# A change to a kernel

A Trainium2 kernel in Tile. Each change is traced through the code before it is run; then its result is given, and at the end why.

## The inputs

From the reference program:

~~~python
D_MODEL = 1024
BATCH = 1
SEQ = 512
DEPTH = 1
DEC_BATCH = 1
DEC_SEQ = 1024
PAST_LEN = 128
N_MEM = 256
MIX_WIDTH = D_MODEL
RET_WIDTH = MIX_WIDTH // 2
RET_HEADS = 4
RET_HEAD_DIM = RET_WIDTH // RET_HEADS
RET_CHUNK = 128
SGU_WIDTH = MIX_WIDTH - RET_WIDTH
SGU_GROUPS = 4
SGU_GROUP_DIM = SGU_WIDTH // SGU_GROUPS
SGU_CHUNK = 128
XA_HEADS = 4
XA_HEAD_DIM = D_MODEL // XA_HEADS
D_FF = ((-(-8 * D_MODEL // 3)) + 255) // 256 * 256
W_IN_COLS = 4 * RET_WIDTH + 2 * SGU_WIDTH
ROPE_BASE = 10000.0
EPS = 1e-6
N_NORMS = 7
NORM_PRE_MIX, NORM_POST_MIX, NORM_PRE_XA, NORM_POST_XA, NORM_MEM, NORM_PRE_FFN, NORM_POST_FFN = range(N_NORMS)
kernel_name = "hybrid_retention_sgu_encoder"
_drawn_inputs = setup_inputs
def setup_inputs(seed: int = 0) -> dict:
    key = jax.random.key(seed)
    ks = jax.random.split(key, 20)
    nrm = jax.random.normal
    f32 = jnp.float32
    base_lg = jnp.log(1.0 - 2.0 ** (-5.0 - jnp.arange(RET_HEADS, dtype=f32)))
    return {
        "x_prompt": nrm(ks[0], (BATCH, SEQ, D_MODEL), f32),
        "x_sample": nrm(ks[1], (DEC_BATCH, DEC_SEQ, D_MODEL), f32),
        "mem_prompt": nrm(ks[2], (BATCH, N_MEM, D_MODEL), f32),
        "mem_sample": nrm(ks[3], (DEC_BATCH, N_MEM, D_MODEL), f32),
        "norm_w": 1.0 + 0.05 * nrm(ks[4], (DEPTH, N_NORMS, D_MODEL), f32),
        "w_in": nrm(ks[5], (DEPTH, D_MODEL, W_IN_COLS), f32) * D_MODEL ** -0.5,
        "ret_log_gamma": base_lg[None, None, :] * jnp.exp(0.1 * nrm(ks[6], (DEPTH, 2, RET_HEADS), f32)),
        "ret_gn_w": 1.0 + 0.05 * nrm(ks[7], (DEPTH, RET_WIDTH), f32),
        "sgu_norm_w": 1.0 + 0.05 * nrm(ks[8], (DEPTH, SGU_WIDTH), f32),
        "sgu_w": nrm(ks[9], (DEPTH, SGU_GROUPS, SGU_CHUNK, SGU_CHUNK), f32) * SGU_CHUNK ** -0.5,
        "sgu_b": 1.0 + 0.1 * nrm(ks[10], (DEPTH, SGU_GROUPS, SGU_CHUNK), f32),
        "w_out": nrm(ks[11], (DEPTH, MIX_WIDTH, D_MODEL), f32) * MIX_WIDTH ** -0.5,
        "xa_wq": nrm(ks[12], (DEPTH, D_MODEL, D_MODEL), f32) * D_MODEL ** -0.5,
        "xa_wkv": nrm(ks[13], (DEPTH, D_MODEL, 2 * D_MODEL), f32) * D_MODEL ** -0.5,
        "xa_wo": nrm(ks[14], (DEPTH, D_MODEL, D_MODEL), f32) * D_MODEL ** -0.5,
        "ffn_w_gu": nrm(ks[15], (DEPTH, D_MODEL, 2 * D_FF), f32) * D_MODEL ** -0.5,
        "ffn_w_down": nrm(ks[16], (DEPTH, D_FF, D_MODEL), f32) * D_FF ** -0.5,
    }
def setup_inputs(seed=0):
    import zlib
    import numpy as np
    out = dict(_drawn_inputs(seed))
    spreads = {}
    factors = {}
    for name, (base, spread) in spreads.items():
        noise = np.random.default_rng([zlib.crc32(name.encode()), seed]).standard_normal(out[name].shape)
        drawn = base * np.exp(spread * noise) if base else spread * noise
        out[name] = __import__('jax').numpy.asarray(drawn.astype(out[name].dtype))
    for name, factor in factors.items():
        out[name] = (out[name] * factor).astype(out[name].dtype)
    return out
~~~

## The kernel

This version passes the check below.

~~~python
import math
from collections import deque
from contextlib import ExitStack
import numpy as np
import concourse.bass as bass
from concourse import mybir
from concourse.masks import make_identity
from concourse._compat import with_exitstack
F32 = mybir.dt.float32
F32R = mybir.dt.float32r
AF = mybir.ActivationFunctionType
ALU = mybir.AluOpType
AX = mybir.AxisListType
P = 128
D = 1024
KT = D // P
NT = 12
SEQS = ((0, 4), (4, 8))
NF = 22
EPS = 1e-6
NP = 11
HALF = 3 * P
PRE_MIX, POST_MIX, PRE_XA, POST_XA, MEM, PRE_FFN, POST_FFN = range(7)
S_RET = 128.0 ** -0.5
S_XA = 256.0 ** -0.5
C_COS, C_SIN, C_P1, C_P2, C_COL = 0, 512, 1536, 1664, 1792
C_W = 1796
S_GN, S_SB, S_NW, S_W = 0, 4, 8, 8 + 7 * KT
class Part:
    def __init__(self, tiles):
        self.tiles = tiles
        self.units = [t[:, i * D : (i + 1) * D] for t in tiles for i in range(3)]
        self.free_ = deque(self.units)
    def alloc(self):
        u = self.free_.popleft()
        u_owner[id(u)] = (self, u)
        return u
u_owner = {}
def free(*units):
    for u in units:
        u_owner.pop(id(u))[0].free_.append(u)
class Ring:
    def __init__(self, slots):
        self.slots = slots
        self.i = -1
    def next(self):
        self.i = (self.i + 1) % len(self.slots)
        return self.slots[self.i]
def carve(units, *specs):
    room = [[u, 0] for u in units]
    out = []
    for w, n in specs:
        slots = []
        for _ in range(n):
            r = next(r for r in room if r[1] + w <= D)
            slots.append(r[0][:, r[1] : r[1] + w])
            r[1] += w
        out.append(Ring(slots))
    return out
@with_exitstack
def encoder_kernel(ctx: ExitStack, tc, x, xTp, xTs, mem, memT, norm_w, w_in, lg, small, sgu_nw, sgu_wT,
                   w_out, wq, wk, wv, wo, wgu, wd, cst, out_p, out_s):
    nc = tc.nc
    V, A, G, T = nc.vector, nc.scalar, nc.gpsimd, nc.tensor
    cpool = ctx.enter_context(tc.tile_pool(name="cpool", bufs=1))
    psp = ctx.enter_context(tc.tile_pool(name="psp", bufs=4, space=bass.MemoryType.PSUM))
    dram = ctx.enter_context(tc.tile_pool(name="dram", bufs=1, space=bass.MemoryType.DRAM))
    n_tag = [0]
    def big(tag, dtype):
        n_tag[0] += 1
        return cpool.tile([P, 3 * D], dtype, tag=tag, name=f"{tag}_{n_tag[0]}")
    RA, RB, RC, RX = (Part([big(f"{n}{i}", F32R) for i in range(3)]) for n in ("ra", "rb", "rc", "rx"))
    FA, FB, FC, FD, FE = (Part([big(n, F32)]) for n in ("fa", "fb", "fc", "fd", "fe"))
    def const(shape, name):
        return cpool.tile(shape, F32, tag=name, name=name)
    def mm():
        return psp.tile([P, 512], F32, tag="mm", name="mm")
    def sm():
        return psp.tile([P, 512], F32, tag="sm", name="sm")
    mixT = [dram.tile([P, KT, P], F32, tag=f"mixT{t}", name=f"mixT{t}") for t in range(NT)]
    oT = [dram.tile([P, KT, P], F32, tag=f"oT{b}", name=f"oT{b}") for b in range(NT)]
    x1d = [dram.tile([P, D], F32, tag=f"x1d{t}", name=f"x1d{t}") for t in range(NT)]
    x2d = [dram.tile([P, D], F32, tag=f"x2d{t}", name=f"x2d{t}") for t in range(NT)]
    kTd = [dram.tile([P, 512], F32, tag=f"kTd{t}", name=f"kTd{t}") for t in range(KT)]
    rsd = dram.tile([4, P], F32, tag="rsd", name="rsd")
    vd = [dram.tile([P, D], F32, tag=f"vd{t}", name=f"vd{t}") for t in range(4)]
    ident = const([P, P], "ident")
    make_identity(nc, ident)
    sml = const([P, S_W], "sml")
    lgt = const([P, 8], "lgt")
    neg_half = const([P, NT], "neg_half")
    V.memset(neg_half, -0.5)
    rs_x = const([P, NT], "rs_x")
    rs_xa = const([P, NT], "rs_xa")
    raw = Ring(list(FA.units))
    def nw(n, k):
        return sml[:, S_NW + n * KT + k : S_NW + n * KT + k + 1]
    def f32(ap):
        return ap.bitcast(F32)
    def split(src, hi, lo):
        A.activation(hi, src, AF.Copy)
        V.tensor_tensor(lo, src, f32(hi), op=ALU.subtract)
    def split_scaled(src, sc, hi, lo):
        A.activation(hi, src, AF.Identity, scale=sc)
        V.scalar_tensor_tensor(lo, src, sc, f32(hi), op0=ALU.mult, op1=ALU.subtract)
    def pair(*parts):
        got = []
        for p in parts * 2:
            while p.free_ and len(got) < 2:
                got.append(p.alloc())
        return tuple(got)
    def load_split(src, to):
        r = raw.next()
        nc.sync.dma_start(r, src)
        split(r, *to)
        return tuple(to)
    def mm3(ps, a, b, first, last):
        T.matmul(ps, lhsT=a[0], rhs=b[0], start=first, stop=False)
        T.matmul(ps, lhsT=a[0], rhs=b[1], start=False, stop=False)
        T.matmul(ps, lhsT=a[1], rhs=b[0], start=False, stop=last)
    uid = [0]
    def tiny(w, tag, bufs=4):
        uid[0] += 1
        return cpool.tile([P, w], F32, tag=tag, name=f"{tag}_{uid[0]}", bufs=bufs)
    def rsqrt(out, ms):
        w = out.shape[-1]
        t = tiny(w, f"rq{w}")
        V.tensor_scalar_add(t, ms, EPS)
        G.tensor_tensor(out, t, neg_half[:, :w], op=ALU.pow)
    def rms_of(sums, out):
        t = tiny(1, "rm1")
        V.tensor_scalar(t, sums[:, 0:1], sums[:, 1:2], 1.0 / D, op0=ALU.add, op1=ALU.mult)
        rsqrt(out, t)
    side = []
    def advance():
        for g in list(side):
            if next(g, side) is side:
                side.remove(g)
    def drain():
        while side:
            advance()
    def half(units, k):
        s = slice((k % 2) * 512, (k % 2) * 512 + 512)
        hi, lo = units[k // 2]
        return hi[:, s], lo[:, s]
    def ksl(pair, k):
        s = slice(k * P, (k + 1) * P)
        return pair[0][:, s], pair[1][:, s]
    cB, cC, sinT = FB.units
    cosT = cB[:, 0:512]
    DT = [cB[:, 512 + h * P : 640 + h * P] for h in range(4)]
    swT = cC[:, 0:512]
    snB = cC[:, 512:1024]
    u_units = FC.units + FD.units
    u_t = [u_units[t // 2][:, (t % 2) * 512 : (t % 2) * 512 + 512] for t in range(NT)]
    wk_units = FE.units
    xp, xu, W = [], [], []
    def xTk(k, t):
        if t < 4:
            p, o = xp[k // 2], (k % 2) * 512 + t * P
        else:
            p, o = xu[k], (t - 4) * P
        return p[0][:, o : o + P], p[1][:, o : o + P]
    def load_pairs(src, n):
        out = []
        for i in range(4):
            r = raw.next()
            nc.sync.dma_start(r, src[i])
            hi, lo = pair(RA)
            for j in range(2):
                s = slice(j * 512, (j + 1) * 512)
                split_scaled(r[:, s], nw(n, 2 * i + j), hi[:, s], lo[:, s])
            out.append((hi, lo))
            yield out
    def z_half(ps, t, a):
        for k in range(4 * a, 4 * a + 4):
            mm3(ps, xTk(k, t), half(W, k), k == 0, k == KT - 1)
    nc.sync.dma_start(sml, small)
    steady = raw.slots
    raw.slots = steady + wk_units + u_units
    first = [mm() for _ in range(4)]
    for i in range(4):
        rx, rw = raw.next(), raw.next()
        ux, uw = pair(RA), pair(RX, RC)
        xp.append(ux)
        W.append(uw)
        for j in range(2) if i == 0 else (None,):
            s = slice(0, D) if j is None else slice(j * 512, (j + 1) * 512)
            nc.sync.dma_start(rx[:, s], xTp[i][:, s])
            nc.sync.dma_start(rw[:, s], w_in[0, i][:, s])
        for j in range(2):
            s, k = slice(j * 512, (j + 1) * 512), 2 * i + j
            split_scaled(rx[:, s], nw(PRE_MIX, k), ux[0][:, s], ux[1][:, s])
            split(rw[:, s], uw[0][:, s], uw[1][:, s])
            for t in range(4):
                mm3(first[t], xTk(k, t), half(W, k), k == 0, k == KT - 1)
    ss_x = const([P, NT], "ss_x")
    def x_stats(t0, t1):
        for t in range(t0, t1):
            r = raw.next()
            nc.sync.dma_start(r, x[t])
            A.activation(r, r, AF.Square, accum_out=ss_x[:, t : t + 1])
        s = slice(t0, t1)
        V.tensor_scalar_mul(ss_x[:, s], ss_x[:, s], 1.0 / D)
        rsqrt(rs_x[:, s], ss_x[:, s])
    def u_out(t, ps):
        A.activation(u_t[t], ps, AF.Gelu_apprx_tanh, scale=rs_x[:, t : t + 1])
    x_stats(0, 4)
    raw.slots, raw.i = steady + wk_units, -1
    for t in range(4):
        u_out(t, first[t])
    first = [mm() for _ in range(4)]
    for k in range(KT):
        r = raw.next()
        nc.sync.dma_start(r, xTs[k])
        hi, lo = pair(RB, RC)
        split_scaled(r, nw(PRE_MIX, k), hi, lo)
        xu.append((hi, lo))
        for i in range(4):
            mm3(first[i], xTk(k, 4 + i), half(W, k), k == 0, k == KT - 1)
    x_stats(4, 8)
    for i in range(4):
        u_out(4 + i, first[i])
    x_stats(8, NT)
    raw.slots, raw.i = steady, -1
    nc.sync.dma_start(swT, sgu_wT)
    nc.sync.dma_start(snB, sgu_nw.partition_broadcast(P))
    nc.sync.dma_start(cosT, cst[:, C_COS : C_COS + 512])
    nc.sync.dma_start(sinT, cst[:, C_SIN : C_SIN + 1024])
    nc.sync.dma_start(lgt, lg.partition_broadcast(P))
    colc = const([P, 4], "colc")
    nc.sync.dma_start(colc, cst[:, C_COL : C_COL + 4])
    ss_m = const([P, 4], "ss_m")
    rs_m = const([P, 4], "rs_m")
    def mem_stats():
        for t in range(4):
            r = raw.next()
            nc.sync.dma_start(r, mem[t])
            A.activation(r, r, AF.Square, accum_out=ss_m[:, t : t + 1])
            yield
        V.tensor_scalar_mul(ss_m, ss_m, 1.0 / D)
        rsqrt(rs_m, ss_m)
        nc.sync.dma_start(rsd.rearrange("t p -> p t"), rs_m)
    side.append(mem_stats())
    def chunk_tiles(c, tiles, post):
        if tiles[0] in (0, 8) and c < 5:
            chunk_tiles.pre = [load_split(w_in[c + 1, i], pair(RX, RC, RA)) for i in range(2)]
        for i, t in enumerate(tiles):
            ps = mm()
            z_half(ps, t, 0)
            if t == NT - 1:
                for p in W[0:2]:
                    free(*p)
                if c < 5:
                    chunk_tiles.pre += [load_split(w_in[c + 1, j], pair(RX, RC, RA)) for j in (2, 3)]
            advance()
            z_half(ps, t, 1)
            if t == NT - 1:
                for p in W[2:4]:
                    free(*p)
                W.clear()
                W.extend(chunk_tiles.pre if c < 5 else [])
            g = post(i, t, ps)
            next(g, None)
            advance()
            side.append(g)
    vs_r, so_r = carve(wk_units, (512, 3), (512, 3))
    def post_u(i, t, ps):
        u_out(t, ps)
        yield
    def post_vs(i, t, ps):
        vg = vs_r.next()
        A.activation(vg, ps, AF.Gelu_apprx_tanh, scale=rs_x[:, t : t + 1])
        st = tiny(6, "bn6")
        V.bn_stats(st, vg)
        mv = tiny(2, "bn2")
        V.bn_aggr(mv, st)
        rs = tiny(1, "rs1")
        rsqrt(rs, mv[:, 1:2])
        V.tensor_scalar(vg, vg, mv[:, 0:1], rs, op0=ALU.subtract, op1=ALU.mult)
        G.tensor_tensor(vg, vg, snB, op=ALU.mult)
        yield
        yield
        sp = sm()
        for g in range(4):
            s = slice(g * P, (g + 1) * P)
            T.matmul(sp[:, s], lhsT=swT[:, s], rhs=vg[:, s], start=True, stop=True)
        so = u_t[t]
        for g in range(4):
            s = slice(g * P, (g + 1) * P)
            V.scalar_tensor_tensor(so[:, s], sp[:, s], sml[:, S_SB + g : S_SB + g + 1], so[:, s],
                                   op0=ALU.add, op1=ALU.mult)
        yield
        pt = sm()
        for g in range(4):
            s = slice(g * P, (g + 1) * P)
            T.transpose(pt[:, s], so[:, s], ident)
        m = so_r.next()
        A.activation(m, pt, AF.Copy)
        nc.sync.dma_start(mixT[t][:, 4:8, :], m.rearrange("p (k t) -> p k t", t=P))
    chunk_tiles(0, range(8, NT), post_u)
    chunk_tiles(1, range(NT), post_vs)
    drain()
    pk_units = FC.units + FD.units
    pks = carve(pk_units, (512, 12))[0].slots
    wk_units = FE.units + [cC]
    z_r, t1_r, t2_r, k_r, kf_r, st_r, rf_r, rb_r, m_r = carve(
        wk_units, (384, 3), (256, 3), (256, 2), (P, 2), (2 * P, 2), (P, 2), (P, 1), (P, 2), (P, 2))
    dec = const([P, 6, 4], "dec")
    pp = wk_units[3][:, 0 : 2 * P]
    nc.sync.dma_start(pp, cst[:, C_P1 : C_P1 + 2 * P])
    for h in range(4):
        lf, lb = lgt[:, h : h + 1], lgt[:, 4 + h : 5 + h]
        V.tensor_scalar_mul(DT[h], pp[:, 0:P], lf)
        V.scalar_tensor_tensor(DT[h], pp[:, P : 2 * P], lb, DT[h], op0=ALU.mult, op1=ALU.add)
        A.activation(DT[h], DT[h], AF.Exp)
        V.tensor_scalar_mul(DT[h], DT[h], S_RET)
        for i, l in enumerate((lf, lf, lb, lb)):
            A.activation(dec[:, i, h : h + 1], colc[:, i : i + 1], AF.Exp, scale=l)
    A.activation(dec[:, 4, :], lgt[:, 0:4], AF.Exp, scale=float(P))
    A.activation(dec[:, 5, :], lgt[:, 4:8], AF.Exp, scale=float(P))
    V.tensor_scalar_mul(dec[:, 1:3, :], dec[:, 1:3, :], S_RET)
    def ret_tile(h, c, n, t, ps, pk, rf):
        ef, kfs, kbs, eb, gf, gb = (dec[:, i, h : h + 1] for i in range(6))
        yp, qT, wb, sg = pk
        z = z_r.next()
        V.tensor_scalar_mul(z, ps[:, 0:384], rs_x[:, t : t + 1])
        A.activation(sg, ps[:, 384:512], AF.Silu, scale=rs_x[:, t : t + 1])
        t1, t2 = t1_r.next(), t2_r.next()
        zq = z[:, 0:256].rearrange("p (a s f) -> p s a f", a=2, s=2)
        t2q = t2.rearrange("p (a s f) -> p s a f", a=2, s=2)
        for s in range(2):
            o = c * P + s * 64
            G.tensor_tensor(t2q[:, s], zq[:, 1 - s],
                            sinT[:, o : o + 64].unsqueeze(1).broadcast_to([P, 2, 64]), op=ALU.mult)
        V.tensor_tensor(t1.rearrange("p (a f) -> p a f", f=64),
                        z[:, 0:256].rearrange("p (a f) -> p a f", f=64),
                        cosT[:, c * 64 : c * 64 + 64].unsqueeze(1).broadcast_to([P, 4, 64]), op=ALU.mult)
        V.tensor_tensor(t1, t1, t2, op=ALU.add)
        q, k, v = t1[:, 0:P], t1[:, P : 2 * P], z[:, 256:384]
        yield
        pa = sm()
        T.transpose(pa[:, 0:P], q, ident)
        T.transpose(pa[:, P : 2 * P], k, ident)
        A.activation(qT, pa[:, 0:P], AF.Copy)
        kT = k_r.next()
        A.activation(kT, pa[:, P : 2 * P], AF.Copy)
        kfb = kf_r.next()
        V.tensor_scalar_mul(kfb[:, 0:P], k, kfs)
        V.tensor_scalar_mul(kfb[:, P : 2 * P], k, kbs)
        yield
        T.matmul(pa[:, 256:384], lhsT=kT, rhs=qT, start=True, stop=True)
        sT = st_r.next()
        V.tensor_tensor(sT, pa[:, 256:384], DT[h], op=ALU.mult)
        pb = sm()
        if c > 0:
            T.matmul(pb[:, 256:384], lhsT=qT, rhs=rf, start=True, stop=True)
            T.matmul(pb[:, P : 2 * P], lhsT=kfb[:, P : 2 * P], rhs=v, start=True, stop=True)
            A.activation(wb, pb[:, P : 2 * P], AF.Copy)
        if c < n - 1:
            T.matmul(pb[:, 0:P], lhsT=kfb[:, 0:P], rhs=v, start=True, stop=True)
            if c == 0:
                V.tensor_copy(rf, pb[:, 0:P])
            else:
                V.scalar_tensor_tensor(rf, rf, gf, pb[:, 0:P], op0=ALU.mult, op1=ALU.add)
        yield
        T.matmul(pa[:, 384:512], lhsT=sT, rhs=v, start=True, stop=True)
        A.activation(yp, pa[:, 384:512], AF.Copy)
        if c > 0:
            V.scalar_tensor_tensor(yp, pb[:, 256:384], ef, yp, op0=ALU.mult, op1=ALU.add)
    def ret_back(h, t0, packs, tail):
        yield from tail
        yield
        n = len(packs)
        eb, gb = dec[:, 3, h : h + 1], dec[:, 5, h : h + 1]
        pend = deque()
        def finish():
            t, y = pend.popleft()
            pt = sm()
            T.transpose(pt[:, :P], y, ident)
            m = m_r.next()
            A.activation(m, pt[:, :P], AF.Identity, scale=sml[:, S_GN + h : S_GN + h + 1])
            nc.sync.dma_start(mixT[t][:, h, :], m)
        rb = None
        for c in range(n - 1, -1, -1):
            yp, qT, wb, sg = packs[c]
            if rb is not None:
                pb = sm()
                T.matmul(pb[:, 0:P], lhsT=qT, rhs=rb, start=True, stop=True)
                V.scalar_tensor_tensor(yp, pb[:, 0:P], eb, yp, op0=ALU.mult, op1=ALU.add)
            if c > 0:
                if rb is None:
                    rb = rb_r.next()
                    V.tensor_copy(rb, wb)
                else:
                    V.scalar_tensor_tensor(rb, rb, gb, wb, op0=ALU.mult, op1=ALU.add)
            st = tiny(6, "bn6")
            V.bn_stats(st, yp)
            mv = tiny(2, "bn2")
            V.bn_aggr(mv, st)
            rs = tiny(1, "rs1")
            rsqrt(rs, mv[:, 1:2])
            V.tensor_scalar(yp, yp, mv[:, 0:1], rs, op0=ALU.subtract, op1=ALU.mult)
            V.tensor_tensor(yp, yp, sg, op=ALU.mult)
            pend.append((t0 + c, yp))
            yield
            if len(pend) > 1:
                finish()
        yield
        while pend:
            finish()
    mT = []
    for h in range(4):
        for t0, n in SEQS:
            packs = []
            rf = rf_r.next()
            def post(c, t, ps):
                pk = pks[c if n == 4 else 4 + c if h % 2 == 0 else 11 - c]
                pk = tuple(pk[:, i * P : (i + 1) * P] for i in range(4))
                packs.append(pk)
                g = ret_tile(h, c, n, t, ps, pk, rf)
                return ret_back(h, t0, packs, g) if c == n - 1 else g
            chunk_tiles(2 + h, range(t0, t0 + n), post)
            if h == 3 and t0 == 0:
                for p in xp:
                    free(*p)
                for mT in load_pairs(memT, MEM):
                    pass
    for p in xu:
        free(*p)
    rsrow = sinT[:, 0:512]
    kv_r = Ring([sinT[:, 512:1024], cosT])
    nc.sync.dma_start(rsrow, rsd.rearrange("t p -> (t p)").partition_broadcast(P))
    wvs = [[load_split(wv[0, i], pair(RB)) for i in range(4)]]
    for c in range(2):
        w = wvs[c]
        if c == 0:
            wvs.append([load_split(wv[1, i], pair(RC)) for i in range(4)])
        for t in range(4):
            ps = mm()
            for k in range(KT):
                a = half(mT, k)
                mm3(ps, [q[:, t * P : (t + 1) * P] for q in a], half(w, k), k == 0, k == KT - 1)
                if k % 4 == 3:
                    advance()
            st = kv_r.next()
            A.activation(st, ps, AF.Identity, scale=rs_m[:, t : t + 1])
            nc.sync.dma_start(vd[t][:, c * 512 : c * 512 + 512], st)
        for p in w:
            free(*p)
    w_o = []
    nxt = load_split(wk[0], pair(RB))
    for d in range(KT):
        w = nxt
        if d + 1 < KT:
            nxt = load_split(wk[d + 1], pair(RB))
        w_o.append(load_split(w_out[d], (RX if d < 4 else RC).units[2 * (d % 4) : 2 * (d % 4) + 2]))
        ps = mm()
        for k in range(KT):
            mm3(ps, ksl(w, k), half(mT, k), k == 0, k == KT - 1)
            if k % 4 == 3:
                advance()
        free(*w)
        st = kv_r.next()
        V.tensor_tensor(st, ps, rsrow, op=ALU.mult)
        nc.sync.dma_start(kTd[d], st)
    drain()
    for p in mT:
        free(*p)
    BLOCKS = ((0, 1, 2, 3), (11, 10, 9, 8), (7, 6, 5, 4))
    PAIRS = ((0, 3), (1, 11), (2, 10), (9, 6), (8, 5), (7, 4))
    nb, *yu = FB.units
    y_r, = carve(yu, (512, 4))
    hT = [None] * 3
    def transposed(tiles, n, out, part):
        for kk in range(KT // 2):
            hi, lo = part.units[2 * kk : 2 * kk + 2]
            for j in range(2):
                k = 2 * kk + j
                pt = sm()
                for i, tl in enumerate(tiles):
                    T.transpose(pt[:, i * P : (i + 1) * P], tl[:, k * P : (k + 1) * P], ident)
                s = slice(j * 512, (j + 1) * 512)
                split_scaled(pt, nw(n, k), hi[:, s], lo[:, s])
            out.append((hi, lo))
            yield
    def project(src, w, n_post, res, dst, groups, a_r, xt_r, stat, use, ahead):
        nc.sync.dma_start(nb, norm_w[n_post].partition_broadcast(P))
        order = [t for b in groups for t in b]
        def fetch(t):
            return load_split(src[t].rearrange("p k t -> p (k t)"), a_r.next())
        def post(t, pss, xt, last):
            sq = tiny(2, "sq2")
            ys = [y_r.next(), y_r.next()]
            for i in range(2):
                A.activation(ys[i], pss[i], AF.Square, accum_out=sq[:, i : i + 1])
            rs = tiny(1, "rs1")
            rms_of(sq, rs)
            for i in range(2):
                s = slice(i * 512, i * 512 + 512)
                V.scalar_tensor_tensor(ys[i], pss[i], rs, nb[:, s], op0=ALU.mult, op1=ALU.mult)
                (V if last else G).tensor_tensor(xt[:, s], xt[:, s], ys[i], op=ALU.add)
            nc.sync.dma_start(dst[t], xt)
            sq = tiny(2, "sq2")
            for i in range(2):
                A.activation(ys[i], xt[:, i * 512 : i * 512 + 512], AF.Square, accum_out=sq[:, i : i + 1])
            stat(t, xt, sq)
        nxt = fetch(order[0])
        for bi, blk in enumerate(groups):
            tiles = []
            for t in blk:
                a = nxt
                pos = order.index(t)
                if pos + 1 < NT:
                    nxt = fetch(order[pos + 1])
                pss = [mm(), mm()]
                for k in range(KT):
                    ak = ksl(a, k)
                    for x0, x1, st, sp in ((0, 0, True, False), (0, 1, False, False), (1, 0, False, True)):
                        for i in range(2):
                            T.matmul(pss[i], lhsT=ak[x0], rhs=w[k][x1][:, i * 512 : i * 512 + 512],
                                     start=st and k == 0, stop=sp and k == KT - 1)
                    if pos == NT - 1:
                        if k == 3:
                            ahead()
                    if k % 4 == 3:
                        advance()
                    if k == 3:
                        xt = xt_r.next()
                        nc.sync.dma_start(xt, res[t])
                post(t, pss, xt, t == order[-1])
                tiles.append(xt)
            g = use(bi, tiles)
            next(g)
            side.append(g)
    def stat_xa(t, xt, sq):
        rms_of(sq, rs_xa[:, t : t + 1])
    wqs = []
    def load_wq(h, d):
        wqs.append(load_split(wq[2 * h + d], RX.units[3 * d : 3 * d + 2]))
    def ahead_xa():
        load_wq(0, 0)
        load_wq(0, 1)
    def use_xa(bi, tiles):
        hT[bi] = []
        yield
        yield
        yield from transposed(tiles, PRE_XA, hT[bi], (RA, RB, RC)[bi])
    project(mixT, w_o, POST_MIX, x, x1d, BLOCKS, Ring([(RA.units[8], RB.units[8]), (RX.units[8], RC.units[8])]),
            Ring(FC.units + FD.units), stat_xa, use_xa, ahead_xa)
    e_r, = carve(FE.units[:2], (512, 4))
    o_r = Ring([FE.units[2], FD.units[0]])
    w_o = []
    khs, vhs = [], []
    def load_k(h):
        r = raw.next()
        for d in range(2):
            nc.sync.dma_start(r[:, d * 512 : d * 512 + 512], kTd[2 * h + d])
        u = RX.units[6:8]
        split(r, *u)
        khs.append(u)
    def load_v(h):
        r = raw.next()
        for t in range(4):
            nc.sync.dma_start(r[:, t * 256 : t * 256 + 256], vd[t][:, h * 256 : h * 256 + 256])
        u = RX.units[5], RX.units[8]
        split(r, *u)
        vhs.append(u)
    def q_proj(bi, d, qh, w):
        ps = mm()
        for k in range(KT):
            mm3(ps, ksl(w, k), half(hT[bi], k), k == 0, k == KT - 1)
            if k % 4 == 3:
                advance()
        s = slice(d * 512, d * 512 + 512)
        split(ps, qh[0][:, s], qh[1][:, s])
    def scores(h, bi, qh):
        sq = 0 if bi == 0 else 1
        kh = khs[h]
        es = []
        for i2 in range(2):
            ps = sm()
            for j in range(2):
                i = 2 * i2 + j
                for d in range(2):
                    a = [q[:, d * 512 + i * P : d * 512 + i * P + P] for q in qh]
                    b = [q[:, d * 512 + sq * 256 : d * 512 + sq * 256 + 256] for q in kh]
                    mm3(ps[:, j * 256 : j * 256 + 256], a, b, d == 0, d == 1)
            mx = tiny(2, "mx2")
            V.reduce_max(mx, ps.rearrange("p (j m) -> p j m", j=2), axis=AX.X)
            e = e_r.next()
            sums = tiny(2, "sm2")
            sc = tiny(2, "sc2")
            for j in range(2):
                t = BLOCKS[bi][2 * i2 + j]
                V.tensor_scalar_mul(sc[:, j : j + 1], rs_xa[:, t : t + 1], S_XA)
            nbias = tiny(2, "nb2")
            V.scalar_tensor_tensor(nbias, mx, -1.0, sc, op0=ALU.mult, op1=ALU.mult)
            for j in range(2):
                s = slice(j * 256, j * 256 + 256)
                A.activation(e[:, s], ps[:, s], AF.Exp, scale=sc[:, j : j + 1], bias=nbias[:, j : j + 1],
                             accum_out=sums[:, j : j + 1])
            V.reciprocal(sums, sums)
            for j in range(2):
                s = slice(j * 256, j * 256 + 256)
                V.tensor_scalar_mul(e[:, s], e[:, s], sums[:, j : j + 1])
            es.append(e)
        return es
    def weights_T(es):
        for m in range(2):
            pt = sm()
            for i in range(4):
                o = (i % 2) * 256 + m * P
                T.transpose(pt[:, i * P : (i + 1) * P], es[i // 2][:, o : o + P], ident)
            s = slice(m * 512, m * 512 + 512)
            split(pt, pT[0][:, s], pT[1][:, s])
    def values(h, bi):
        sq = 0 if bi == 0 else 1
        o = o_r.next().rearrange("p (t d q) -> p t d q", t=4, d=2)
        for d in range(2):
            ps = mm()
            for m in range(2):
                vo = (2 * sq + m) * 256 + d * P
                mm3(ps, [q[:, vo : vo + P] for q in vhs[h]],
                    [q[:, m * 512 : m * 512 + 512] for q in pT], m == 0, m == 1)
            A.activation(o[:, :, d, :], ps.rearrange("p (t q) -> p t q", t=4), AF.Copy)
        for i, t in enumerate(BLOCKS[bi]):
            nc.sync.dma_start(oT[t][:, 2 * h : 2 * h + 2, :], o[:, i])
    qh, pT = (RA.units[8], RB.units[8]), (RX.units[2], RC.units[8])
    load_k(0)
    load_v(0)
    before = None
    for h in range(4):
        for bi in range(3):
            last = bi == 2
            q_proj(bi, 0, qh, wqs[2 * h])
            if last and h < 3:
                load_wq(h + 1, 0)
            if before is not None:
                weights_T(before[2])
            q_proj(bi, 1, qh, wqs[2 * h + 1])
            if last and h < 3:
                load_wq(h + 1, 1)
            if before is not None:
                values(*before[:2])
            if bi == 0 and h > 0:
                load_v(h)
            if h == 3 and bi < 2:
                w_o += [load_split(wo[4 * bi + i], (RA, RB)[bi].units[2 * i : 2 * i + 2]) for i in range(4)]
            before = (h, bi, scores(h, bi, qh))
            if last and h < 3:
                load_k(h + 1)
    drain()
    def finish_xa():
        yield
        weights_T(before[2])
        yield
        values(*before[:2])
    nrow = raw.slots.pop()
    raw.i = 0
    nc.sync.dma_start(nrow, norm_w[PRE_FFN].partition_broadcast(P))
    NAMES = ("A11", "S2", "A12", "S3", "S1", "A22", "S4")
    S = {}
    sd = {n: dram.tile([P, 4, HALF], F32, tag=f"sd{n}", name=f"sd{n}") for n in NAMES}
    def take_S():
        tiles = RC.tiles + RX.tiles[1:] + [big("fd", F32R), big("fe", F32R)]
        for n, t in zip(NAMES, tiles):
            S[n] = t[:, 0 : 4 * HALF], t[:, 4 * HALF : 8 * HALF]
    def s_views(n):
        return [q.rearrange("p (k t) -> p k t", t=HALF) for q in S[n]]
    def k4(ap):
        return ap.rearrange("p (k t) -> p k t", t=P)
    def use_ffn(i, tiles):
        g, j = divmod(i, 3)
        js = slice(j * P, (j + 1) * P)
        yield
        yield
        if i == 0:
            take_S()
        ps = []
        for a in range(2):
            for b in range(2):
                pt = sm()
                for k in range(4):
                    kk = 4 * b + k
                    T.transpose(pt[:, k * P : (k + 1) * P], tiles[a][:, kk * P : (kk + 1) * P], ident)
                ps.append(pt)
            yield
        p11, p12, p21, p22 = ps
        def emit(n, src, psum=False):
            if g == 0:
                hi, lo = s_views(n)
                split(k4(src), hi[:, :, js], lo[:, :, js])
                return
            if psum:
                c = y_r.next()
                A.activation(c, src, AF.Copy)
                src = c
            nc.sync.dma_start(sd[n][:, :, js], k4(src))
        emit("A11", p11, True)
        emit("A12", p12, True)
        t21, s1 = y_r.next(), y_r.next()
        A.activation(t21, p21, AF.Copy)
        V.tensor_tensor(s1, p22, t21, op=ALU.add)
        emit("S1", s1)
        emit("A22", p22, True)
        s2 = y_r.next()
        V.tensor_tensor(s2, s1, p11, op=ALU.subtract)
        emit("S2", s2)
        V.tensor_tensor(t21, p11, t21, op=ALU.subtract)
        emit("S3", t21)
        V.tensor_tensor(s1, p12, s2, op=ALU.subtract)
        emit("S4", s1)
    def stat_ffn(t, xt, sq):
        rs = tiny(1, "rs1")
        rms_of(sq, rs)
        V.scalar_tensor_tensor(xt, xt, rs, nrow, op0=ALU.mult, op1=ALU.mult)
    TS = {}
    queue = deque()
    t_r = Ring(RA.units[0:5])
    land = [raw.slots, FB.units[0:2]]
    tmps = [FB.units[2][:, 0:512], FB.units[2][:, 512:D], None, None]
    def load_raw(q):
        p, up = divmod(q % (2 * NP), 2)
        for i in range(2):
            nc.sync.dma_start(land[q % 2][i], wgu[up * NF + 2 * p + i])
    def sums(q):
        r, r2 = land[q % 2]
        b11, b21, b12, b22 = r[:, 0:512], r[:, 512:D], r2[:, 0:512], r2[:, 512:D]
        t1, t2, t3, t4 = tmps
        G.tensor_tensor(t1, b12, b11, op=ALU.subtract)
        G.tensor_tensor(t2, b22, t1, op=ALU.subtract)
        G.tensor_tensor(t3, b22, b12, op=ALU.subtract)
        G.tensor_tensor(t4, b21, t2, op=ALU.subtract)
        queue.extend((q, i, t) for i, t in enumerate((b11, t2, b21, t3, t1, t4, b22)))
    def make_T():
        if queue:
            q, i, src = queue.popleft()
            u = t_r.next()
            split(src, u[:, 0:512], u[:, 512:D])
            TS[q, i] = u
    def ahead_ffn():
        load_raw(0)
    side.append(finish_xa())
    project(oT, w_o, POST_XA, x1d, x2d, PAIRS, Ring([(RA.units[8], RB.units[8]), RX.units[0:2]]),
            Ring(FC.units), stat_ffn, use_ffn, ahead_ffn)
    tmps[2:] = [FA.units[2][:, 0:512], FA.units[2][:, 512:D]]
    sums(0)
    for _ in range(5):
        make_T()
    drain()
    ext = FC.tiles[0]
    hidden = RB.tiles[0]
    cs_r = Ring([t[:, i * HALF : (i + 1) * HALF] for t in [big("rb1", F32)] for i in range(8)])
    acc = [u for t in (big("rb2", F32), big("rx0", F32)) for u in Part([t]).units]
    wds = RA.units[5:7], RA.units[7:9]
    tiles_of = [[PAIRS[3 * g + i][j] for j in range(2) for i in range(3)] for g in range(2)]
    def down(first, pos):
        ps = [sm(), sm()]
        for f in range(2):
            o = f * 2 * 2 * HALF + pos * P
            a = hidden[:, o : o + P], hidden[:, 2 * HALF + o : 2 * HALF + o + P]
            for i in range(2):
                mm3(ps[i], a, [q[:, i * 512 : i * 512 + 512] for q in wds[f]], f == 0, f == 1)
        for i in range(2):
            s = acc[pos][:, i * 512 : i * 512 + 512]
            if first:
                A.activation(s, ps[i], AF.Copy)
            else:
                V.tensor_tensor(s, s, ps[i], op=ALU.add)
        return ps
    def final(g, pos, x_r, last):
        t = tiles_of[g][pos]
        a = acc[pos]
        xt = x_r.next()
        nc.sync.dma_start(xt, x2d[t])
        sq = tiny(2, "sq2")
        for i in range(2):
            j = jk_r.next()
            A.activation(j, a[:, i * 512 : i * 512 + 512], AF.Square, accum_out=sq[:, i : i + 1])
        rs = tiny(1, "rs1")
        rms_of(sq, rs)
        dst = out_p[t * P : (t + 1) * P, :] if t < 4 else out_s[(t - 4) * P : (t - 3) * P, :]
        for i in range(2):
            s = slice(i * 512, i * 512 + 512)
            V.scalar_tensor_tensor(a[:, s], a[:, s], rs, frow[:, s], op0=ALU.mult, op1=ALU.mult)
            (G if i == 0 and not last else V).tensor_tensor(a[:, s], a[:, s], xt[:, s], op=ALU.add)
            nc.sync.dma_start(dst[:, s], a[:, s])
    frow = ext[:, 0:D]
    x_r = Ring([ext[:, D : 2 * D]])
    jk_r = Ring([ext[:, 2 * D : 2 * D + 512], ext[:, 2 * D + 512 : 3 * D]])
    s_land = Ring([ext[:, 0 : 4 * HALF], ext[:, 4 * HALF : 8 * HALF]])
    NG = 2 * 2 * NP
    SV = {}
    pend = None
    for q in range(NG):
        g, r = divmod(q, 2 * NP)
        p, up = divmod(r, 2)
        c = {}
        if up == 0:
            gated = c
        for step in range(7):
            u = TS.pop((q, step))
            name = NAMES[step]
            ps = mm()[:, 0:HALF]
            for k in range(4):
                b = [v[:, k * HALF : (k + 1) * HALF] for v in S[name]]
                a = u[:, k * P : (k + 1) * P], u[:, 512 + k * P : 512 + (k + 1) * P]
                mm3(ps, a, b, k == 0, k == 3)
            if step == 0:
                c[11] = cs_r.next()
                A.activation(c[11], ps, AF.Copy)
            elif step == 1:
                c[12] = cs_r.next()
                V.tensor_tensor(c[12], c[11], ps, op=ALU.add)
            elif step == 2:
                V.tensor_tensor(c[11], c[11], ps, op=ALU.add)
            elif step == 3:
                c[22] = cs_r.next()
                V.tensor_tensor(c[22], c[12], ps, op=ALU.add)
            elif step == 4:
                p5 = ps
                V.tensor_tensor(c[12], c[12], ps, op=ALU.add)
            elif step == 5:
                c[21] = cs_r.next()
                V.tensor_tensor(c[21], c[22], ps, op=ALU.add)
                V.tensor_tensor(c[22], c[22], p5, op=ALU.add)
            else:
                V.tensor_tensor(c[12], c[12], ps, op=ALU.add)
            for n in {2: (11,), 5: (21, 22), 6: (12,)}.get(step, ()):
                if up == 0:
                    A.activation(c[n], c[n], AF.Silu)
                else:
                    G.tensor_tensor(c[n], c[n], gated[n], op=ALU.mult)
            if step == 0 and q + 1 < NG:
                load_raw(q + 1)
            if step == 2 and q + 1 < NG:
                sums(q + 1)
            make_T()
            if step in (2, 4, 6) and q > 1:
                pos = step // 2 - 1 + 3 * up
                down(p == 1, pos)
            if up and step == 3:
                for i in range(2):
                    nc.sync.dma_start(land[1][i], wd[2 * p + i])
            if r == 2 * NP - 1 and g == 0:
                t = s_land.next()
                nc.sync.dma_start(t, sd[name].rearrange("p k t -> p (k t)"))
                split(t, *S[name])
            if g == 1 and p == 0 and step in (2, 4, 6):
                pos = step // 2 - 1 + 3 * up
                if pos == 0:
                    nc.sync.dma_start(frow, norm_w[POST_FFN].partition_broadcast(P))
                final(0, pos, x_r, False)
        if up:
            for i in range(2):
                split(land[1][i], *wds[i])
            for n, o in ((11, 0), (21, HALF), (12, 4 * HALF), (22, 5 * HALF)):
                split(c[n], hidden[:, o : o + HALF], hidden[:, 2 * HALF + o : 3 * HALF + o])
    more = [u for t in RC.tiles[:1] for u in Part([big("rc0", F32)]).units]
    x_r = Ring([x_r.slots[0]] + more)
    for pos in range(6):
        down(False, pos)
        final(1, pos, x_r, pos == 5)
def _tables():
    f = np.float32
    half = 64
    inv = np.power(f(10000.0), -np.arange(half, dtype=f) / f(half)).astype(f)
    ang = np.arange(1024, dtype=f)[:, None] * inv[None, :]
    cos = np.cos(ang).astype(f).reshape(8, P, half).transpose(1, 0, 2).reshape(P, 512)
    sin = np.sin(ang).astype(f).reshape(8, P, half).transpose(1, 0, 2)
    sin = np.stack([-sin, sin], axis=2).reshape(P, 1024)
    i = np.arange(P, dtype=f)
    dist = i[None, :] - i[:, None]
    cols = np.stack([i + 1, P - 1 - i, i, P - i], axis=1)
    return np.concatenate([cos, sin, np.maximum(dist, 0), np.maximum(-dist, 0), cols], axis=1).astype(f)
def _layout(inp):
    c = np.ascontiguousarray
    a = {k: np.asarray(v) for k, v in inp.items()}
    x = np.concatenate([a["x_prompt"][0], a["x_sample"][0]], axis=0)
    mem = np.concatenate([a["mem_prompt"][0], a["mem_sample"][0]], axis=0)
    xT = x.T.reshape(KT, P, NT * P)
    w = a["w_in"][0]
    heads = [np.concatenate([w[:, g * 512 + h * P : g * 512 + h * P + P] for g in range(4)], axis=1)
             for h in range(4)]
    chunks = [w[:, 2048:2560], w[:, 2560:3072]] + heads
    def kpairs(m):
        return m.reshape(KT // 2, 2, P, 512).transpose(0, 2, 1, 3).reshape(KT // 2, P, D)
    def cols(m):
        n = m.shape[1] // P
        return c(m.reshape(KT, P, n, P).transpose(2, 1, 0, 3).reshape(n, P, D))
    nwv = a["norm_w"][0]
    small = np.concatenate([
        a["ret_gn_w"][0].reshape(4, P).T,
        a["sgu_b"][0].T,
        nwv.reshape(7 * KT, P).T,
    ], axis=1)
    wkv = a["xa_wkv"][0]
    return {
        "x": c(x.reshape(NT, P, D)),
        "xTp": c(xT[:, :, :512].reshape(4, 2, P, 512).transpose(0, 2, 1, 3).reshape(4, P, D)),
        "xTs": c(xT[:, :, 512:]),
        "mem": c(mem.reshape(4, P, D)),
        "memT": c(mem.T.reshape(4, 2, P, 512).transpose(0, 2, 1, 3).reshape(4, P, D)),
        "norm_w": c(nwv),
        "w_in": c(np.stack([kpairs(m) for m in chunks])),
        "lg": c(a["ret_log_gamma"][0].reshape(8)),
        "small": c(small),
        "sgu_nw": c(a["sgu_norm_w"][0]),
        "sgu_wT": c(a["sgu_w"][0].transpose(2, 0, 1).reshape(P, 512)),
        "w_out": c(a["w_out"][0].reshape(KT, P, D)),
        "wq": cols(a["xa_wq"][0]),
        "wk": cols(wkv[:, :D]),
        "wv": c(np.stack([kpairs(wkv[:, D + i * 512 : D + i * 512 + 512]) for i in range(2)])),
        "wo": c(a["xa_wo"][0].reshape(KT, P, D)),
        "wgu": cols(a["ffn_w_gu"][0]),
        "wd": c(a["ffn_w_down"][0].reshape(NF, P, D)),
        "cst": c(_tables()),
    }
_OUTS = [((512, D), "float32"), ((1024, D), "float32")]
def kernel(**inputs):
    import concourse.bacc as _bacc
    import concourse.tile as _tile
    from concourse.bass_utils import run_bass_kernel_spmd as _run
    nc = _bacc.Bacc("TRN2", target_bir_lowering=False, num_devices=1)
    arrays, args = {}, []
    for name, a in _layout(inputs).items():
        arrays[f"in_{name}_dram"] = a
        args.append(nc.dram_tensor(f"in_{name}_dram", a.shape, mybir.dt.from_np(a.dtype), kind="ExternalInput").ap())
    for i, (shape, dtype) in enumerate(_OUTS):
        dt = mybir.dt.from_np(np.dtype(dtype))
        args.append(nc.dram_tensor(f"out_{i}_dram", shape, dt, kind="ExternalOutput").ap())
    with _tile.TileContext(nc) as tc:
        encoder_kernel(tc, *args)
    r = _run(nc, [arrays], core_ids=[0])
    got = tuple(r.results[0][f"out_{i}_dram"][None] for i in range(len(_OUTS)))
    return got
~~~

## The check

Each version is built for the chip and then run in the instruction-level simulator with its race detector on. The run must end, and the outputs must be finite and agree with the reference within bounds. A version can fail by a data race, a semaphore race, a deadlock, NaN or inf, wrong values, a read of memory that it has not written, or a refusal by the build. The simulator fills memory that was never written with NaN and refuses most reads of bytes that still belong to an earlier tile. Tile gives a tile its slot at its first write; tiles of one tag take their slots in the order in which the code first writes them, while other ready work may be reordered; a deadlock over slots is found when the kernel is built.

## Change 1, to the kernel above

~~~diff
--- before.py
+++ after.py
@@ -470,7 +470,7 @@
     BLOCKS = ((0, 1, 2, 3), (11, 10, 9, 8), (7, 6, 5, 4))
     PAIRS = ((0, 3), (1, 11), (2, 10), (9, 6), (8, 5), (7, 4))
     nb, *yu = FB.units
-    y_r, = carve(yu, (512, 4))
+    y_r = Ring([yu[0][:, 0:512], yu[0][:, 512:D], yu[1][:, 0:512]])
     hT = [None] * 3
     def transposed(tiles, n, out, part):
         for kk in range(KT // 2):
@@ -521,8 +521,7 @@
                             T.matmul(pss[i], lhsT=ak[x0], rhs=w[k][x1][:, i * 512 : i * 512 + 512],
                                      start=st and k == 0, stop=sp and k == KT - 1)
                     if pos == NT - 1:
-                        if k == 3:
-                            ahead()
+                        ahead(k)
                     if k % 4 == 3:
                         advance()
                     if k == 3:
@@ -538,9 +537,10 @@
     wqs = []
     def load_wq(h, d):
         wqs.append(load_split(wq[2 * h + d], RX.units[3 * d : 3 * d + 2]))
-    def ahead_xa():
-        load_wq(0, 0)
-        load_wq(0, 1)
+    def ahead_xa(k):
+        if k == 3:
+            load_wq(0, 0)
+            load_wq(0, 1)
     def use_xa(bi, tiles):
         hT[bi] = []
         yield
@@ -675,6 +675,7 @@
         js = slice(j * P, (j + 1) * P)
         yield
         yield
+        yield
         if i == 0:
             take_S()
         ps = []
@@ -697,33 +698,34 @@
                 A.activation(c, src, AF.Copy)
                 src = c
             nc.sync.dma_start(sd[n][:, :, js], k4(src))
-        emit("A11", p11, True)
-        emit("A12", p12, True)
-        t21, s1 = y_r.next(), y_r.next()
+        t21, s1, s2 = y_r.next(), y_r.next(), y_r.next()
         A.activation(t21, p21, AF.Copy)
         V.tensor_tensor(s1, p22, t21, op=ALU.add)
         emit("S1", s1)
-        emit("A22", p22, True)
-        s2 = y_r.next()
         V.tensor_tensor(s2, s1, p11, op=ALU.subtract)
         emit("S2", s2)
         V.tensor_tensor(t21, p11, t21, op=ALU.subtract)
         emit("S3", t21)
         V.tensor_tensor(s1, p12, s2, op=ALU.subtract)
         emit("S4", s1)
+        emit("A11", p11, True)
+        emit("A12", p12, True)
+        emit("A22", p22, True)
     def stat_ffn(t, xt, sq):
         rs = tiny(1, "rs1")
         rms_of(sq, rs)
         V.scalar_tensor_tensor(xt, xt, rs, nrow, op0=ALU.mult, op1=ALU.mult)
     TS = {}
     queue = deque()
-    t_r = Ring(RA.units[0:5])
-    land = [raw.slots, FB.units[0:2]]
-    tmps = [FB.units[2][:, 0:512], FB.units[2][:, 512:D], None, None]
+    t_r = Ring(RA.units[3:8])
+    land = [raw.slots, None]
+    tmps = [yu[1][:, 512:D], None, None, nrow[:, 0:512]]
     def load_raw(q):
         p, up = divmod(q % (2 * NP), 2)
         for i in range(2):
             nc.sync.dma_start(land[q % 2][i], wgu[up * NF + 2 * p + i])
+    def sum4(q):
+        G.tensor_tensor(tmps[3], land[q % 2][0][:, 512:D], tmps[1], op=ALU.subtract)
     def sums(q):
         r, r2 = land[q % 2]
         b11, b21, b12, b22 = r[:, 0:512], r[:, 512:D], r2[:, 0:512], r2[:, 512:D]
@@ -731,7 +733,8 @@
         G.tensor_tensor(t1, b12, b11, op=ALU.subtract)
         G.tensor_tensor(t2, b22, t1, op=ALU.subtract)
         G.tensor_tensor(t3, b22, b12, op=ALU.subtract)
-        G.tensor_tensor(t4, b21, t2, op=ALU.subtract)
+        if q > 0:
+            sum4(q)
         queue.extend((q, i, t) for i, t in enumerate((b11, t2, b21, t3, t1, t4, b22)))
     def make_T():
         if queue:
@@ -739,21 +742,26 @@
             u = t_r.next()
             split(src, u[:, 0:512], u[:, 512:D])
             TS[q, i] = u
-    def ahead_ffn():
-        load_raw(0)
+    def ahead_ffn(k):
+        if k == 0:
+            load_raw(0)
+        elif k == 3:
+            t = big("ra0", F32)
+            land[1] = [t[:, 0:D], t[:, D : 2 * D]]
+            tmps[1:3] = [t[:, 2 * D : 2 * D + 512], t[:, 2 * D + 512 : 3 * D]]
+            sums(0)
+            for _ in range(5):
+                make_T()
     side.append(finish_xa())
     project(oT, w_o, POST_XA, x1d, x2d, PAIRS, Ring([(RA.units[8], RB.units[8]), RX.units[0:2]]),
             Ring(FC.units), stat_ffn, use_ffn, ahead_ffn)
-    tmps[2:] = [FA.units[2][:, 0:512], FA.units[2][:, 512:D]]
-    sums(0)
-    for _ in range(5):
-        make_T()
-    drain()
+    sum4(0)
+    tmps[0] = nrow[:, 512:D]
     ext = FC.tiles[0]
     hidden = RB.tiles[0]
     cs_r = Ring([t[:, i * HALF : (i + 1) * HALF] for t in [big("rb1", F32)] for i in range(8)])
     acc = [u for t in (big("rb2", F32), big("rx0", F32)) for u in Part([t]).units]
-    wds = RA.units[5:7], RA.units[7:9]
+    wds = []
     tiles_of = [[PAIRS[3 * g + i][j] for j in range(2) for i in range(3)] for g in range(2)]
     def down(first, pos):
         ps = [sm(), sm()]
@@ -807,6 +815,7 @@
                 b = [v[:, k * HALF : (k + 1) * HALF] for v in S[name]]
                 a = u[:, k * P : (k + 1) * P], u[:, 512 + k * P : 512 + (k + 1) * P]
                 mm3(ps, a, b, k == 0, k == 3)
+            advance()
             if step == 0:
                 c[11] = cs_r.next()
                 A.activation(c[11], ps, AF.Copy)
@@ -853,6 +862,9 @@
                     nc.sync.dma_start(frow, norm_w[POST_FFN].partition_broadcast(P))
                 final(0, pos, x_r, False)
         if up:
+            if not wds:
+                t = big("fb", F32R)
+                wds += [(t[:, 0:D], t[:, D : 2 * D]), (t[:, 2 * D : 3 * D], RA.units[8])]
             for i in range(2):
                 split(land[1][i], *wds[i])
             for n, o in ((11, 0), (21, HALF), (12, 4 * HALF), (22, 5 * HALF)):
~~~

### Trace

1. The diff, hunk by hunk.
- `y_r` goes from four 512-wide slots of `yu` to three; `yu[1][:, 512:D]` leaves the ring.
- `ahead(k)` runs for every k of the last tile.
- `ahead_xa(k)` acts at k == 3 only.
- `use_ffn` gains a third leading `yield`.
- `t21, s1, s2` are taken together; the A11, A12 and A22 emits move to the end.
- `t_r` moves to `RA.units[3:8]`; `land[1]` is set later; `tmps[0]` is `yu[1][:, 512:D]`, `tmps[3]` is `nrow[:, 0:512]`.
- `sum4` is split from `sums` and skipped there for q == 0.
- `ahead_ffn`: `load_raw(0)` at k == 0; at k == 3 a new F32 tile of tag "ra0", `sums(0)` and five `make_T`.
- After `project`: `drain()` is removed, `sum4(0)` runs, `tmps[0]` becomes `nrow[:, 512:D]`, `wds` starts empty.
- `advance()` is added after each FFN step's matmuls.
- `wds` comes from a new F32R tile of tag "fb" plus `RA.units[8]`.

2. The three-slot `y_r`. `post` holds two slots, which fit. The tail of `use_ffn` from `t21, s1, s2` has no yield, so `post` cannot interleave with it. For g == 1, `emit(..., True)` takes `c = y_r.next()`. The ring wraps to t21's slot, then s1's, then s2's. The DMAs of S3, S4 and S2 that read those slots are traced before the copies, and all slots lie in tile "fb", so Tile orders each copy behind its DMA.

3. `ahead_xa` runs at pos 11, k == 3 as before. Nothing moves.

4. Yield timing. `project` calls `next(g)` once, and each tile gives two `advance()` calls. For pair i < 5:
- First tile of the next pair: k == 3 reaches yield 2, k == 7 reaches yield 3.
- Second tile: k == 3 runs `take_S` (for i == 0 only) and the transposes of `tiles[0]`; k == 7 transposes `tiles[1]`.
- The tile after: k == 3 runs the emits.

Does `xt_r` (three `FC.units`) overwrite a tile before it is transposed? Pair 0 holds slots 0 and 1. Pos 2 loads slot 2. Pos 3 loads slot 0 at k == 3, and `if k % 4 == 3: advance()` stands above `xt = xt_r.next()`, so the transpose is traced first. Pos 4 loads slot 1, already read at pos 3, k == 7. The pattern repeats for each pair, and no tile is lost.

PSUM "sm" has 4 slots, and p11 to p22 take all four. At pos 2i+5, k == 3, the next generator asks for "sm" again. The emits of pair i were traced at pos 2i+4, so the slots are released. `take_S` at pos 3 writes only at pos 4, long after `finish_xa` ended at pos 1.

5. The last tile, pos 11. `order` ends (8, 5), (7, 4). Pair 4 emits would fall at pos 12, which does not exist: pair 4 is appended after pos 9, yields twice in pos 10, and transposes at pos 11, k == 3 and k == 7. Its emits are still pending when `project` returns, and so is all of pair 5. Both are handled in step 8.

6. `load_raw(0)` at k == 0. `raw.slots` has two slots after the `pop()`. The fetch of tile 4 was split at pos 10, and pos 11 fetches nothing. The slots are free.

7. The new "ra0" tile and `t_r` at k == 3. `w_o[0:4]` are pairs in `RA.units[0:8]`, read by the matmuls for k = 0 to 3. `ahead(k)` follows the k == 3 matmuls, and k = 4 to 7 read RB units. Old tile ra0 is units 0 to 2 and has no later user, since `t_r` left it. It releases after the k == 1 matmuls, and t2 then gets the slot. Operands of `sums` are SBUF F32 on GpSimd, which is legal. The five `make_T` calls take b11, t2, b21, t3 and t1 into units 3 to 7. Unit 8, in the fetch ring, is untouched. t4 is queue entry 5 and is popped at q = 0, step 0, after `sum4(0)`. `sum4(0)` writes `nrow[:, 0:512]` after the last `stat_ffn` read, in the same tile "fa". `nrow[:, 512:D]` is first written by `sums(1)`. Both writes are ordered by Tile.

8. Without `drain()`, `side` holds pair 4 (emits pending) and pair 5 (one yield consumed). In q = 0:
- Step 0: pair 4 emits; pair 5 reaches yield 2.
- Step 1: yield 3.
- Step 2: transposes of tile 7, after the pair 4 emits freed "sm".
- Step 3: transposes of tile 4.
- Step 4: pair 5 emits.

Both pairs have g == 1 and write only `sd`, which is read at r == 21. `S` for g == 0 was completed by pair 2. `down` first takes "sm" at q = 2. `ext` (the FC tile) is first written at q = 21, after the transposes. Program order holds for all of these.

9. Does any DMA still land in "fb"? `land[1]` and `tmps` are now in the new ra0 tile and "fa". `nb` and `y_r` are last used at q = 0, step 4, and t1 of q = 0 was split at pos 11. The new "fb" tile is first written at the end of q = 1 by `split(land[1][i], *wds[i])`, so the old tile is released and no slot cycle forms. `wds[1]` uses `RA.units[8]`, an F32R unit last read by the matmuls of pos 10. `down` reads `wds` from q = 2, after that write. Reusing an F32 tag as F32R has the same 12 KiB size, so the space total does not grow.

10. `land[1]` is set at pos 11, before `load_raw(1)` at q = 0, step 0. At q = 1, step 3, `wd` lands in `land[1]`. Are the weights of q = 1 split by then? The queue runs five ahead: step s of q pops entry s+5. (0,5) and (0,6) go at steps 0 and 1, `sums(1)` fills the queue at step 2, and (1,0) to (1,4) go at steps 2 to 6. b22 of q = 1 is split at q = 1, step 1, ahead of the `wd` load. Does `load_raw(2)` at q = 1, step 0 meet b22 of q = 0? That was split at q = 0, step 1. `sums(1)` overwrites t4 at step 2, and t4 of q = 0 was split at step 0.

11. `t_r` has five slots: at step s the matmuls read a slot and `make_T` then refills that slot, after the read is traced. The tags rb1, rb2 and rx0 are first written at q = 0 or later, after pos 11, which holds the last reads of RB and `RX.units[0:2]`. The "mm" tiles rotate as before, and the `advance()` between a step's matmuls and its evacuation takes only "sm".

12. No step found a fault. The riskiest new accesses are the pair 5 work deferred into the FFN loop and the reload of `xt` slots at pos 2i+3. The first is closed by `advance()` in each step, which finishes pair 5 at q = 0, step 4, before `down` and `s_land`. The second is closed by `advance()` standing above `xt = xt_r.next()`. A slot deadlock on "sm", "ra0" or "fb" remains the residual risk, but every release depends only on work traced earlier. The version is expected to pass.

Verdict before the run: it passes the check (chance of passing: 85 in 100).

### Result

The version passed the check.

## Why change 1 passed

A near version deadlocked:

~~~text
DeadlockException: Deadlock detected!
Tile rc0_25_16849 (needed by I-16962, InstDMACopy from kernel.py::783) is waiting for a slot of tag 'rc0' of pool 'cpool' (bufs=1); all of that tag's slots are held by rc0_7_69.
Tile fb_24_9258 (needed by I-9259, InstActivation from kernel.py::101) is waiting for a slot of tag 'fb' of pool 'cpool' (bufs=1); all of that tag's slots are held by fb_14_76.
If the tiles on a line above must be live at the same time, raise bufs= for their tag or give some of them another tag.
  line 944, in kernel: with _tile.TileContext(nc) as tc:
~~~

From that version to this one:

~~~diff
--- before.py
+++ after.py
@@ -757,4 +757,5 @@
             Ring(FC.units), stat_ffn, use_ffn, ahead_ffn)
     sum4(0)
+    tmps[0] = nrow[:, 512:D]
     ext = FC.tiles[0]
     hidden = RB.tiles[0]
~~~

The riskiest place is the reuse of tag "fb" (bufs=1) by `t = big("fb", F32R)` for `wds`. By Tile's slot rule, the new tile gets its slot only after every access to the old "fb" tile is done.

`tmps[0]` starts as `yu[1][:, 512:D]`, inside the old tile. `sums(q + 1)` writes t1 there at step 2 of each q up to 42. The line `tmps[0] = nrow[:, 512:D]` moves t1 into "fa" before `sums(1)`. The old tile's last users are then pair 5's emits at q = 0, step 4, ahead of `split(land[1][i], *wds[i])` at the end of q = 1.

The near version lacks that line, and its message shows fb_24_9258 waiting on fb_14_76. The waiting activation I-9259 is likely the hi copy in `split`. Releasing fb_14_76 needs `sums(43)` at q = 42, whose weights land in `land[1]`. That load is ordered behind the blocked split's read of `land[1]`, which closes the cycle. The rc0 line is likely a consequence: rc0_7_69 holds `S["A11"]` until its last read at q = 43, step 0.

In the original kernel `FB.units` also served `land` and `tmps`, but tag "fb" was never allocated twice. The build found the deadlock, so no program resulted. This version's chip behaviour: not run.

The trace in hindsight. Two statements are false, and neither changes the verdict. Step 9 put the last use of `nb` at q = 0, step 4, but `nb` is last read in `post` at pos 11; only `y_r` lasts to q = 0, step 4. Step 4 gave its emit timing for every pair i < 5, but pair 4 has no tile after pos 11 and emits at q = 0, step 0, as steps 5 and 8 then found. Step 9 decided it: it asked whether anything still used "fb" at the first write of the new tile. It placed `tmps` in the new ra0 tile and "fa", put the last `y_r` use at q = 0, step 4, and noted that t1 of q = 0 was split at pos 11. Step 7 had `nrow[:, 512:D]` first written by `sums(1)`. Step 12 named other accesses as riskiest and left "fb" as a residual doubt, without quoting `tmps[0] = nrow[:, 512:D]` as the closing line. The pass settles the slot doubts on "sm", "ra0" and "fb" for the build. No step rested on left-out lines.

To carry over. When a change allocates a second tile under a bufs=1 tag, list every view of the old tile, including those kept in lists such as `tmps` or `land`. Check that the last access through each view does not depend on the new tile's first write.
